# Two-layer post-norm transformer forward pass with gated FFNs and two mixers

A Trainium2 kernel in raw Bass, and a series of changes to it. Each change is traced through the code, then its result is given.

The kernel runs six phases in `ORDER` over 256 tokens of width 1024: four gated FFNs and two mixing phases, each followed by a residual layer norm. Every matmul over a weight unit is made of three passes over high and low parts; the scalar engine copies the high part and the vector engine subtracts to get the low part. The sync engine streams weight units through a raw ring of three slots, and the split units occupy a ring of six. An FFN has eleven hidden chunks: two written out, eight in a hardware loop of four pairs, and a last one interleaved with the norm. Counting semaphores such as `chunk_done`, `hid_ready`, `hidT_hi`, `hidT_lo` and `y_done` order the five engines, and each phase's base count is computed when the kernel is built.

## The inputs

The reference program's inputs, by name, type and shape:

~~~text
x: float32 [1, 256, 1024]
positions: int32 [1, 256]
ln_gain: float32 [2, 3, 1024]
ln_bias: float32 [2, 3, 1024]
ffn1_w_in: float32 [2, 1024, 5632]
ffn1_w_out: float32 [2, 2816, 1024]
ffn2_w_in: float32 [2, 1024, 5632]
ffn2_w_out: float32 [2, 2816, 1024]
ab_w_in: float32 [1, 1024, 2048]
ab_w_o: float32 [1, 1024, 1024]
diff_lambda: float32 [1, 4, 64]
diff_subln: float32 [1, 128]
pool_w: float32 [1, 4, 128, 128]
pool_scale: float32 [1, 512]
c_w_in: float32 [1, 1024, 4096]
c_w_o: float32 [1, 1024, 1024]
c_norm: float32 [1, 128]
hgrn_gamma: float32 [2, 1024]
~~~

## The kernel

This version passes the check below. Parts that the changes do not touch are left out, as marked.

~~~python
from contextlib import ExitStack
import concourse.bass as bass
from concourse import mybir
ALU = mybir.AluOpType
ACT = mybir.ActivationFunctionType
AX = mybir.AxisListType
F32 = mybir.dt.float32
F32R = mybir.dt.float32r
I32 = mybir.dt.int32
U8 = mybir.dt.uint8
P = 128
D = 1024
SEQ = 256
TT = SEQ // P
KB = D // P
D_FF = 2816
FC = 256
NC = D_FF // FC
NPAIR = (NC - 3) // 2
NH = NC + 1
HEADS_A = 4
POOLS = (2, 4, 8, 16)
UNIT = 2048
RAW = 3
RING = 6
LEVELS = (64, 32, 16, 8, 4, 2, 1)
NL = len(LEVELS)
N_DECAY = NL + 2
DEPTH = 2
ALPHA = (2 * DEPTH) ** 0.25
LN_EPS = 1e-5
LAMBDA_INIT = 0.2
SM_SCALE = 64 ** -0.5
TWO_PI_1, TWO_PI_2, TWO_PI_3 = 6.28125, 0.0019350051879882812, 3.019916050561733e-07
ROUND = 1.5 * 2.0 ** 23
NEG = -1e30
C_ID = 0
C_CAUSAL = C_ID + P
C_INVF = C_CAUSAL + P
C_BAND = C_INVF + 32
C_DECAY = C_BAND + 4 * 3 * P
C_MASK = C_DECAY + N_DECAY * P
C_END = C_MASK + NL * P
ORDER = ("F0", "AB", "F1", "F2", "C", "F3")
def build(nc, x, positions, ln_gain, ln_bias, ffn1_w_in, ffn1_w_out, ffn2_w_in, ffn2_w_out, ab_w_in, ab_w_o,
          diff_lambda, diff_subln, pool_w, pool_scale, c_w_in, c_w_o, c_norm, hgrn_gamma, consts, out):
    with ExitStack() as ctx:
        def sb(name, shape, dt=F32):
            return ctx.enter_context(nc.sbuf_tensor(name, shape, dt))
        def sem(name):
            return ctx.enter_context(nc.semaphore(name))
# ... lines 52 to 81 left out
        psum = ctx.enter_context(nc.psum_tensor("psum", [P, 8, 512], F32))
        bank = [psum[:, i] for i in (0, 1, 4, 5, 2, 3, 6, 7)]
        pair = [psum[:, 2 * i:2 * i + 2] for i in (0, 2, 1, 3)]
        Y = [bank[0:2], bank[2:4]]
        G = bank[4:6]
        T = bank[6:8]
        raw_landed = [sem(f"raw_landed{i}") for i in range(RAW)]
        hi_ready, lo_ready, unit_used = sem("hi_ready"), sem("lo_ready"), sem("unit_used")
        x_landed = [sem(f"x_landed{t}") for t in range(TT)]
        const_landed, gb_landed = sem("const_landed"), sem("gb_landed")
        chunk_done = [sem(f"chunk_done{t}") for t in range(TT)]
        silu_ready, hid_ready, hidT_done, hidT_hi, hidT_lo = (
            sem("silu_ready"), sem("hid_ready"), sem("hidT_done"), sem("hidT_hi_ready"), sem("hidT_lo_ready"))
# ... lines 95 to 98 left out
        S = {n: sem(n) for n in (
# ... lines 100 to 109 left out
        FFN_UNITS = 3 * NC
        AB_CHUNKS = (0, 1, 2, 3)
        OUT_UNITS = {"AB": (2, 3, 0, 1), "C": (0, 1, 2, 3)}
        GROUPS = 4
        SLOTS = [((0, 0), (1, 0), (0, 1), (1, 1))] + [((0, 0), (0, 1), (1, 0), (1, 1))] * (GROUPS - 1)
        C_CHUNKS = tuple((g, j) for g in range(GROUPS) for j in range(2))
# ... lines 116 to 121 left out
        N_UNITS = at
        AHEAD = 3
        FFN = {"F0": (0, ffn1_w_in, ffn1_w_out), "F1": (0, ffn2_w_in, ffn2_w_out),
               "F2": (1, ffn1_w_in, ffn1_w_out), "F3": (1, ffn2_w_in, ffn2_w_out)}
        NORMS = {"F0": (0, 0.5 / ALPHA), "AB": (1, 1.0 / ALPHA), "F1": (2, 0.5 / ALPHA),
                 "F2": (3, 0.5 / ALPHA), "C": (4, 1.0 / ALPHA), "F3": (5, 0.5 / ALPHA)}
        SILUS = {"F0": 0, "F1": 1, "F2": 2, "F3": 3}
        BEFORE_C = "F2" if "C" in ORDER else None
        BEFORE_AB = "F0" if "AB" in ORDER else None
# ... lines 131 to 136 left out
        for m, name in enumerate(ORDER):
# ... lines 138 to 141 left out
            for kind in kinds:
                if kind in "AO":
                    n_used += 1
                    used_by.append((unit_used, n_used, 4))
                elif kind == "B":
                    n_chunk += 1
                    used_by.append((chunk_done[TT - 1], n_chunk, 2))
                else:
                    used_by.append((y_done, 2 * (m + 1), 0))
        block = ctx.enter_context(nc.Block())
        def region(a, *shape):
            n = 1
            for s in shape:
                n *= s
            v = arena[:, a:a + n]
            if len(shape) == 2:
                v = v.rearrange("p (a b) -> p a b", a=shape[0])
            if len(shape) == 3:
                v = v.rearrange("p (a b c) -> p a b c", a=shape[0], b=shape[1])
            return v
        def tile_half(a, t):
            return a.rearrange("p (j t f) -> p j t f", j=2, t=TT)[:, :, t]
        kT = region(0, HEADS_A, SEQ)
        v_tok = region(1024, TT, 512)
        qk_rot = region(2048, 2, TT, 512)
        u_tok = region(2048, TT, 512)
        qT = region(4096, HEADS_A, SEQ)
# ... lines 169 to 202 left out
        LV = [pair[1], pair[3]]
        Y_MIX = {"AB": [bank[4:6], bank[0:2]], "C": [bank[4:6], bank[2:4]]}
        @block.sync
        def _(sp):
            def load_gate_up(n, n_static, w, kh, c):
                load_halves(n, n_static, w, kh, 2, 0, c)
            def load_halves(n, n_static, w, kh, parts, g0, c):
                if not (type(n) is int and n < RAW):
                    sp.wait_ge(lo_ready, n - RAW + 1)
                dst = raw[:, n_static % RAW].rearrange("p (k g f) -> p k g f", k=4, g=2)
                src = w.rearrange("(k p) (g f) -> p k g f", p=P, g=parts)
# ... lines 214 to 216 left out
            def load_rows(n, n_static, w, c):
                sp.wait_ge(lo_ready, n - RAW + 1)
                for k in range(2):
                    sp.dma_start(raw[:, n_static % RAW, k * D:(k + 1) * D], w[bass.ds((2 * c + k) * P, P), :]
                                 ).then_inc(raw_landed[n_static % RAW], 16)
            for name in ORDER:
                s0 = phases[name]
                if name in FFN:
# ... lines 225 to 228 left out
                    if s0 == 0:
                        sp.dma_start(x_tok[:, 1], x[0, P:2 * P]).then_inc(x_landed[1], 16)
                    for kh in range(2):
                        load_gate_up(s0 + 2 + kh, s0 + 2 + kh, wi, kh, 1)
# ... lines 233 to 244 left out
                else:
                    w_in, w_out, order = ((ab_w_in[0], ab_w_o[0], AB_CHUNKS) if name == "AB"
                                          else (c_w_in[0], c_w_o[0], C_CHUNKS))
                    for j, c in enumerate(order):
                        for kh in range(2):
                            n = s0 + 2 * j + kh
                            if name == "C":
                                load_halves(n, n, w_in, kh, 4, 2 * c[1], c[0])
                                continue
                            sp.wait_ge(lo_ready, n - RAW + 1)
                            for k in range(0, 4, 2):
                                sp.dma_start(
                                    raw[:, n % RAW, k * 512:(k + 2) * 512].rearrange("p (k f) -> p k f", k=2),
                                    w_in.rearrange("(k p) f -> p k f", p=P)[:, 4 * kh + k:4 * kh + k + 2,
                                                                            c * 512:(c + 1) * 512]
                                ).then_inc(raw_landed[n % RAW], 16)
                    for i, m in enumerate(OUT_UNITS[name]):
                        n = s0 + 2 * len(order) + i
                        load_rows(n, n, w_out, m)
            for t in range(TT):
                for h in range(2):
                    sp.wait_ge(x_ready, 4 * len(ORDER) - 3 + 2 * t + h)
                    sp.dma_start(out[0, t * P:(t + 1) * P, h * 512:(h + 1) * 512],
                                 x_tok[:, t, h * 512:(h + 1) * 512]).then_inc(out_stored, 16)
            sp.wait_ge(out_stored, 16 * 4)
        @block.scalar
        def _(act):
            steps = [0]
            def step(ins):
                steps[0] += 1
                ins.then_inc(act_step, 1)
                act.wait_ge(act_step, steps[0])
            def split_hi(n, i=None):
                slot, use = n % RAW, n // RAW
                if n >= N_UNITS:
                    return
                if i is None:
                    act.wait_ge(raw_landed[slot], 32 * (use + 1))
                    if n >= RING:
                        used, value, _ = used_by[n - RING]
                        act.wait_ge(used, value)
                else:
                    used, value, per_iteration = used_by[n - RING]
                    act.wait_ge(raw_landed[slot], i * (32 * RING // RAW) + 32 * (use + 1))
                    act.wait_ge(used, i * per_iteration + value)
                nc.scalar.copy(w_hi[:, n % RING], raw[:, slot]).then_inc(hi_ready, 1)
            def xT_split(m, t):
                for h in range(2):
                    act.wait_ge(xT_done, 4 * m + 2 * t + h + 1)
                    nc.scalar.copy(xT_hi[:, 4 * h:4 * h + 4, t * P:(t + 1) * P],
                                   T[h].rearrange("p (k f) -> p k f", k=4)).then_inc(xT_hi_ready, 1)
            def ffn_silu(name, t, c, g):
                act.wait_ge(chunk_done[t], c + (CHUNKS_BEFORE[name] + 1))
                nc.scalar.activation(ffn_tok[:, 0, t], g[:, 0:FC], ACT.Silu).then_inc(silu_ready, 1)
            def ffn_hidT(name, c, par):
                act.wait_ge(hidT_done, c + (SILUS[name] * NH + 1))
                nc.scalar.copy(hT_hi[:, par], T[0]).then_inc(hidT_hi, 1)
            def ffn(name, m):
                s0, hid = phases[name], 2 * SILUS[name] * NC
                if m:
                    xT_split(m, 0)
                split_hi(s0 + 3)
                ffn_silu(name, 0, 0, G[0])
                xT_split(m, 1)
                act.wait_ge(hid_ready, hid + 1)
                ffn_silu(name, 0, 1, G[1])
                split_hi(s0 + 4)
                ffn_silu(name, 1, 0, G[0])
                split_hi(s0 + 5)
                ffn_hidT(name, 0, 0)
                act.wait_ge(hid_ready, hid + 3)
                ffn_silu(name, 1, 1, G[1])
                split_hi(s0 + 6)
                split_hi(s0 + 7)
                ffn_hidT(name, 1, 1)
                if name == BEFORE_AB:
                    act.wait_ge(S["angles_ready"], 1)
                    nc.scalar.activation(sincos, ang[:, 4:6].rearrange("p a (t f) -> p a t f", t=TT), ACT.Sin
                                         ).then_inc(S["sincos_ready"], 1)
                    act.wait_ge(S["lambda_products"], 1)
                    nc.scalar.activation(lam[:, 2:4], lam[:, 0:2], ACT.Exp).then_inc(S["lambda_exps"], 1)
                if name == "F1" and BEFORE_C:
                    act.wait_ge(S["bound_args"], 1)
                    nc.scalar.activation(gam, gam, ACT.Exp).then_inc(S["bound_exps"], 1)
                with act.Fori(0, NPAIR) as i:
                    for par in range(2):
                        n, c = s0 + 8 + 3 * par, i * 2 + (2 + par)
                        for t in range(TT):
                            split_hi(n + t, i)
                            ffn_silu(name, t, c, G[t])
                        split_hi(n + 2, i)
                        ffn_hidT(name, c, par)
                n, c = s0 + FFN_UNITS - 1, NC - 1
                split_hi(n)
                split_hi(n + 1)
                for t in range(TT):
                    ffn_silu(name, t, c, G[t])
                    if t == 0:
                        split_hi(n + 2)
                    act.wait_ge(hidT_done, c + t + (SILUS[name] * NH + 1))
                    nc.scalar.copy(tile_half(hT_hi[:, 0], t), tile_half(T[0], t)).then_inc(hidT_hi, 1)
                    if t == 0:
                        split_hi(n + 3)
            def mix_ab(m):
                s0 = phases["AB"]
                k = CHUNKS_BEFORE["AB"]
# ... lines 351 to 355 left out
                split_hi(s0 + AHEAD + 4)
                act.wait_ge(chunk_done[0], k + 3)
                nc.scalar.copy(v_tok[:, 0], G[0]).then_inc(S["v_ready"], 1)
                for i in range(4):
                    act.wait_ge(S["qkT_done"], i + 1)
# ... lines 361 to 363 left out
                split_hi(s0 + AHEAD + 5)
                act.wait_ge(chunk_done[1], k + 3)
                nc.scalar.copy(v_tok[:, 1], G[1]).then_inc(S["v_ready"], 1)
                exps(0)
                exps(1)
# ... lines 369 to 409 left out
            def u_copy(t):
                act.wait_ge(chunk_done[t], CHUNKS_BEFORE["AB"] + 4)
                nc.scalar.copy(u_tok[:, t], G[t]).then_inc(S["u_ready"], 1)
            def wT_copy(it):
                t = it % 2
                act.wait_ge(S["weightsT_done"], it + 1)
                nc.scalar.copy(wT[t].rearrange("p h b f -> p (h b f)"), bank[2 * t][:, 0:2 * P * (t + 1)]
                               ).then_inc(S["weightsT_ready"], 1)
# ... lines 418 to 425 left out
            def mix_c(m):
# ... lines 427 to 429 left out
                for g in range(GROUPS):
                    par = g % 2
                    for slot, (j, t) in enumerate(SLOTS[g]):
# ... lines 433 to 435 left out
                        if g == 0 and slot == 3:
                            log_decay(g)
                            head_kqT(0)
                        act.wait_ge(chunk_done[t], k + 2 * g + j + 1)
                        src = G[j] if g == 0 else G[t]
                        if j == 0:
# ... lines 442 to 486 left out
            def log_decay(g):
                par = g % 2
                act.wait_ge(S["f_ready"], 2 * g + 2)
                step(nc.scalar.activation(logf, logf, ACT.Ln))
                if g >= 2:
                    act.wait_ge(S["exponents_done"], 4 * (g - 1))
                nc.scalar.copy(hT_hi[:, par].rearrange("p (t f) -> p t f", t=TT), logf).then_inc(S["logf_hi"], 1)
            def head_kqT(hd):
                act.wait_ge(S["kqT_done"], hd + 1)
                if hd >= 2:
                    act.wait_ge(S["levels_done"], 2 * hd - 2)
                nc.scalar.copy(kqT[:, hd % 2].rearrange("p a f -> p (a f)"), bank[0]).then_inc(S["kqT_ready"], 1)
            def head_exp(hd):
                act.wait_ge(S["exponents_done"], 2 * hd + 2)
# ... lines 501 to 506 left out
            def head_state(hd):
                act.wait_ge(S["klT_done"], hd + 1)
                nc.scalar.copy(klT, bank[0][:, 0:P]).then_inc(S["klT_ready"], 1)
                act.wait_ge(S["state_done"], hd + 1)
                nc.scalar.copy(state, bank[0][:, 0:P]).then_inc(S["state_ready"], 1)
            def head_squares(hd):
                act.wait_ge(S["head_done"], hd + 1)
                for t in range(TT):
                    col = 2 * (hd % 2) + t
                    nc.scalar.activation(bank[1][:, (2 + t) * P:(3 + t) * P], bank[1][:, t * P:(t + 1) * P],
                                         ACT.Square, accum_out=ssq[:, 0, col:col + 1]).then_inc(S["head_squares"], 1)
            def oT_split(p):
                act.wait_ge(S["headT_done"], p + 1)
                nc.scalar.activation(xT_hi[:, 2 * p:2 * p + 2].rearrange("p h f -> p (h f)"), bank[0], ACT.Copy,
                                     scale=cols[:, 1:2]).then_inc(S["headT_hi"], 1)
            act.dma_start(ident[:], consts[:, C_ID:C_ID + P]).then_inc(const_landed, 16)
            act.dma_start(x_tok[:, 0], x[0, 0:P]).then_inc(x_landed[0], 16)
            split_hi(0)
            xT_split(0, 0)
# ... lines 526 to 535 left out
        def _(dve):
            steps = [0]
            def step(ins):
                steps[0] += 1
                ins.then_inc(dve_step, 1)
                dve.wait_ge(dve_step, steps[0])
            def split_lo(n, i=None):
                if n >= N_UNITS:
                    return
                dve.wait_ge(hi_ready, n + 1 if i is None else i * RING + (n + 1))
                nc.vector.tensor_tensor(w_lo[:, n % RING], raw[:, n % RAW], w_hi[:, n % RING].bitcast(F32),
                                        ALU.subtract).then_inc(lo_ready, 1)
            def xT_split(m, t):
                for h in range(2):
                    dve.wait_ge(xT_hi_ready, 4 * m + 2 * t + h + 1)
                    dst = (slice(None), slice(4 * h, 4 * h + 4), slice(t * P, (t + 1) * P))
                    nc.vector.tensor_tensor(xT_lo[dst], T[h].rearrange("p (k f) -> p k f", k=4),
                                            xT_hi[dst].bitcast(F32), ALU.subtract).then_inc(xT_lo_ready, 1)
            def norm_stats(name, t):
                n, factor = NORMS[name]
                y = Y if name in FFN else Y_MIX[name]
                dve.wait_ge(y_done, 2 * n + t + 1)
                for h in range(2):
                    xs = x_tok[:, t, h * 512:(h + 1) * 512]
                    step(nc.vector.scalar_tensor_tensor(out=xs, in0=y[t][h], scalar=factor, in1=xs,
                                                        op0=ALU.mult, op1=ALU.add))
                    step(nc.vector.bn_stats(stats[:, t, h], xs))
                nc.vector.bn_aggr(mv[:, t], stats[:, t].rearrange("p a b -> p (a b)")).then_inc(var_ready, 1)
            def norm_gain(name, t):
                n = NORMS[name][0]
                dve.wait_ge(var_ready, 2 * n + t + 1)
                dve.wait_ge(gb_landed, 32 * (n + 1))
                for h in range(2):
                    xs = x_tok[:, t, h * 512:(h + 1) * 512]
                    ins = nc.vector.scalar_tensor_tensor(out=xs, in0=xs, scalar=mv[:, t, 0:1],
                                                         in1=ln_gb[:, 0, h * 512:(h + 1) * 512],
                                                         op0=ALU.subtract, op1=ALU.mult)
                step(ins)
            def norm_scale(name, t):
                n = NORMS[name][0]
                dve.wait_ge(rstd_ready, 2 * n + t + 1)
                for h in range(2):
                    xs = x_tok[:, t, h * 512:(h + 1) * 512]
                    nc.vector.scalar_tensor_tensor(out=xs, in0=xs, scalar=rstd[:, t:t + 1],
                                                   in1=ln_gb[:, 1, h * 512:(h + 1) * 512],
                                                   op0=ALU.mult, op1=ALU.add).then_inc(x_ready, 1)
            def norm(name, t):
                norm_stats(name, t)
                norm_gain(name, t)
                norm_scale(name, t)
            def ffn_hidden(name, t, g, nth, hid):
                dve.wait_ge(silu_ready, nth + (2 * SILUS[name] * NC + 1))
                nc.vector.tensor_tensor(hid, g[:, FC:2 * FC], ffn_tok[:, 0, t], ALU.mult).then_inc(hid_ready, 1)
            def ffn_hidT(name, c, par):
                dve.wait_ge(hidT_hi, c + (SILUS[name] * NH + 1))
                nc.vector.tensor_tensor(hT_lo[:, par], T[0], hT_hi[:, par].bitcast(F32),
                                        ALU.subtract).then_inc(hidT_lo, 1)
            def ffn(name, m):
                s0 = phases[name]
                if m:
                    xT_split(m, 0)
                else:
                    split_lo(s0 + 2)
                if m:
                    norm(ORDER[m - 1], 1)
                else:
                    split_lo(s0 + 3)
                ffn_hidden(name, 0, G[0], 0, ffn_tok[:, 1, 0])
                if m:
                    split_lo(s0 + 3)
                xT_split(m, 1)
                ffn_hidden(name, 0, G[1], 1, ffn_tok[:, 0, 0])
                split_lo(s0 + 4)
                if name == BEFORE_C:
                    lower_bound(0)
                ffn_hidden(name, 1, G[0], 2, ffn_tok[:, 1, 1])
                split_lo(s0 + 5)
                ffn_hidT(name, 0, 0)
                ffn_hidden(name, 1, G[1], 3, ffn_tok[:, 0, 1])
                if name == "F1" and BEFORE_C:
                    layer_c_tables()
                if name == BEFORE_C:
                    lower_bound(1)
                split_lo(s0 + 6)
                split_lo(s0 + 7)
                ffn_hidT(name, 1, 1)
                if name == BEFORE_AB:
                    rope_tables()
                if name == "F1" and BEFORE_C:
                    lower_bound_args()
                if name == BEFORE_C:
                    lower_bound(2)
                    lower_bound(3)
                with dve.Fori(0, NPAIR) as i:
                    for par in range(2):
                        n, c = s0 + 8 + 3 * par, i * 2 + (2 + par)
                        for t in range(TT):
                            split_lo(n + t, i)
                            ffn_hidden(name, t, G[t], c * 2 + t, ffn_tok[:, 1, t])
                        split_lo(n + 2, i)
                        ffn_hidT(name, c, par)
                n, c = s0 + FFN_UNITS - 1, NC - 1
                if name == BEFORE_AB:
                    head_constants()
                split_lo(n)
                split_lo(n + 1)
                ffn_hidden(name, 0, G[0], c * 2, ffn_tok[:, 1, 0])
                split_lo(n + 2)
                last_hidT(name, 0)
                split_lo(n + 3)
                norm_stats(name, 0)
                ffn_hidden(name, 1, G[1], c * 2 + 1, ffn_tok[:, 1, 1])
                norm_gain(name, 0)
                last_hidT(name, 1)
                norm_scale(name, 0)
            def last_hidT(name, t):
                dve.wait_ge(hidT_hi, NC + t + SILUS[name] * NH)
                nc.vector.tensor_tensor(tile_half(hT_lo[:, 0], t), tile_half(T[0], t),
                                        tile_half(hT_hi[:, 0], t).bitcast(F32), ALU.subtract).then_inc(hidT_lo, 1)
            def rope_tables():
                dve.wait_ge(S["ab_tables_landed"], 16 * 5)
# ... lines 657 to 680 left out
            def head_constants():
                dve.wait_ge(S["lambda_exps"], 1)
                step(nc.vector.tensor_tensor(lam[:, 4:5], lam[:, 3:4], lam[:, 2:3], ALU.subtract))
                step(nc.vector.tensor_scalar(lam[:, 5:6], lam[:, 4:5], LAMBDA_INIT, None, ALU.subtract))
                factor = (1.0 - LAMBDA_INIT) * P ** 0.5
                step(nc.vector.tensor_scalar(cols[:, 0:1], cols[:, 0:1], factor, None, ALU.mult))
            def rope(i, t):
                dve.wait_ge(chunk_done[t], CHUNKS_BEFORE["AB"] + i + 1)
                g = G[i].rearrange("p (h a f) -> p h a f", h=8, a=2)
                o = qk_rot[:, i, t].rearrange("p (h a f) -> p h a f", h=8, a=2)
# ... lines 691 to 700 left out
                nc.vector.tensor_tensor(o[:, :, 0], o[:, :, 0], tmp[:, :, 0], ALU.subtract)
                nc.vector.tensor_tensor(o[:, :, 1], o[:, :, 1], tmp[:, :, 1], ALU.add).then_inc(S["rope_done"], 1)
            def mix_ab(m):
                s0 = phases["AB"]
                xT_split(m, 0)
                norm(ORDER[m - 1], 1)
                split_lo(s0 + AHEAD)
                dve.wait_ge(S["sincos_ready"], 1)
                rope(0, 0)
                xT_split(m, 1)
                split_lo(s0 + AHEAD + 1)
                rope(1, 0)
                split_lo(s0 + AHEAD + 2)
                rope(0, 1)
                split_lo(s0 + AHEAD + 3)
                rope(1, 1)
                split_lo(s0 + AHEAD + 4)
                split_lo(s0 + AHEAD + 5)
                maxima(0)
                maxima(1)
                weights(0)
                weights(1)
                split_lo(s0 + AHEAD + 6)
                maxima(2)
                weights(2)
                split_lo(s0 + AHEAD + 7)
                maxima(3)
                weights(3)
                for g in range(4):
                    dve.wait_ge(S["poolT_hi"], 2 * (g // 2) + 2)
                    nc.vector.scalar_tensor_tensor(
                        out=xT_lo[:, 4 + g], in0=bank[4 + g // 2][:, (g % 2) * SEQ:(g % 2 + 1) * SEQ],
                        scalar=cols[:, 2 + g:3 + g], in1=xT_hi[:, 4 + g].bitcast(F32),
                        op0=ALU.mult, op1=ALU.subtract).then_inc(S["poolT_lo"], 1)
                split_lo(s0 + AHEAD + 8)
                split_lo(s0 + AHEAD + 9)
                for t in range(TT):
                    dve.wait_ge(S["o_rms"], t + 1)
                    nc.vector.tensor_tensor(o_tok[:, t].rearrange("p (h f) -> p h f", h=4),
                                            T[t].rearrange("p (h f) -> p h f", h=4),
                                            ssq[:, 1, 4 * t:4 * t + 4].unsqueeze(2).to_broadcast([P, 4, P]),
                                            ALU.mult).then_inc(S["o_ready"], 1)
                split_lo(s0 + AHEAD + 10)
                for t in range(TT):
                    dve.wait_ge(S["oT_hi"], t + 1)
                    nc.vector.scalar_tensor_tensor(
                        out=xT_lo[:, 0:4, t * P:(t + 1) * P], in0=bank[2 + t].rearrange("p (h f) -> p h f", h=4),
                        scalar=cols[:, 0:1], in1=xT_hi[:, 0:4, t * P:(t + 1) * P].bitcast(F32),
                        op0=ALU.mult, op1=ALU.subtract).then_inc(S["oT_lo"], 1)
                split_lo(s0 + AHEAD + 11)
                norm("AB", 0)
# ... lines 752 to 779 left out
            def layer_c_tables():
                dve.wait_ge(S["c_tables_landed"], 16)
                nc.vector.tensor_copy(decay[:], stage[:, 0:N_DECAY])
                step(nc.vector.tensor_copy(level_mask[:], stage[:, N_DECAY:]))
# ... lines 784 to 861 left out
            def logf_split(g):
                hi, lo = (a[:, g % 2].rearrange("p (t f) -> p t f", t=TT) for a in (hT_hi, hT_lo))
                dve.wait_ge(S["logf_hi"], g + 1)
                nc.vector.tensor_tensor(lo, logf, hi.bitcast(F32), ALU.subtract).then_inc(S["logf_lo"], 1)
# ... lines 866 to 925 left out
                if name == "AB":
                    mix_ab(m)
                elif name == "C":
                    mix_c(m)
                else:
                    ffn(name, m)
            norm(ORDER[-1], 1)
        @block.gpsimd
        def _(pool):
            steps = [0]
            def step(ins):
                steps[0] += 1
                ins.then_inc(pool_step, 1)
                pool.wait_ge(pool_step, steps[0])
            step(nc.gpsimd.memset(mhalf[:], -0.5))
            def load_gb(n):
                l, j = divmod(n, 3)
                for a, src in enumerate((ln_gain, ln_bias)):
                    pool.dma_start(ln_gb[:, a], src[l, j:j + 1].to_broadcast([P, D])).then_inc(gb_landed, 16)
            def norm(n):
                for t in range(TT):
                    pool.wait_ge(var_ready, 2 * n + t + 1)
                    step(nc.gpsimd.tensor_scalar(veps[:, t:t + 1], mv[:, t, 1:2], 1.0, LN_EPS / ALPHA ** 2,
                                                 ALU.mult, ALU.add))
                    nc.gpsimd.tensor_tensor(rstd[:, t:t + 1], veps[:, t:t + 1], mhalf[:, 0:1], ALU.pow
                                            ).then_inc(rstd_ready, 1)
# ... lines 952 to 968 left out
            for n, name in enumerate(ORDER):
# ... lines 970 to 987 left out
                norm(n)
                pool.wait_ge(x_ready, 4 * (n + 1))
                if n + 1 < len(ORDER) and ORDER[n + 1] in FFN:
                    load_gb(n + 1)
# ... lines 992 to 998 left out
        def _(pe):
            def xT(m, t):
                for h in range(2):
                    if m:
                        pe.wait_ge(x_ready, 4 * (m - 1) + 2 * t + h + 1)
                    elif h == 0:
                        pe.wait_ge(x_landed[t], 16)
                    if t:
                        pe.wait_ge(xT_lo_ready, 4 * m + h + 1)
                    for k in range(4):
                        ins = nc.tensor.transpose(T[h][:, k * P:(k + 1) * P],
                                                  x_tok[:, t, (4 * h + k) * P:(4 * h + k + 1) * P], ident[:])
                    ins.then_inc(xT_done, 1)
            def three_passes(dst, a_hi, a_lo, b_hi, b_lo, first, last):
                nc.tensor.matmul(dst, a_hi, b_hi, start=first, stop=False)
                nc.tensor.matmul(dst, a_hi, b_lo, start=False, stop=False)
                return nc.tensor.matmul(dst, a_lo, b_hi, start=False, stop=last)
            FIRST, SECOND = range(4), range(4, KB)
            def project(n, i, t, g, blocks=range(KB)):
                for kh in range(2):
                    kks = [kk for kk in blocks if kk // 4 == kh]
                    if not kks:
                        continue
                    pe.wait_ge(lo_ready, n + kh + 1 if i is None else i * RING + (n + kh + 1))
                    slot = (n + kh) % RING
                    for kk in kks:
                        k, ts = kk % 4, slice(t * P, (t + 1) * P)
                        ins = three_passes(g, xT_hi[:, kk, ts], xT_lo[:, kk, ts],
                                           w_hi[:, slot, k * 512:(k + 1) * 512], w_lo[:, slot, k * 512:(k + 1) * 512],
                                           kk == 0, kk == KB - 1)
                    if kk == KB - 1:
                        ins.then_inc(chunk_done[t], 1)
                    elif t == TT - 1 and kk == 3:
                        ins.then_inc(unit_used, 1)
            def first_chunks(m, n):
                if m == 0:
                    xT(0, 0)
                pe.wait_ge(xT_lo_ready, 4 * m + 2)
                project(n, None, 0, G[0])
                project(n + 2, None, 0, G[1], FIRST)
                xT(m, 1)
                project(n + 2, None, 0, G[1], SECOND)
                pe.wait_ge(xT_lo_ready, 4 * m + 4)
            def rows(n, i, t, a_hi, a_lo, first, last, free, y=Y, ks=(0, 1)):
                pe.wait_ge(lo_ready, n + 1 if i is None else i * RING + (n + 1))
                slot = n % RING
                for k in ks:
                    for h in range(2):
                        cs = slice(k * D + h * 512, k * D + (h + 1) * 512)
                        ins = three_passes(y[t][h], a_hi(k), a_lo(k), w_hi[:, slot, cs], w_lo[:, slot, cs],
                                           first and k == 0, last and k == 1)
                if free and not last and 1 in ks:
                    ins.then_inc(unit_used, 1)
                return ins
            def down(name, n, i, c, par, t, first, last, ks=(0, 1)):
                if t == 0 or last_chunk(c):
                    pe.wait_ge(hidT_lo, c + (SILUS[name] * NH + 1) + (t if last_chunk(c) else 0))
                o = t * P
                ins = rows(n, i, t, lambda k: hT_hi[:, par, k * SEQ + o:k * SEQ + o + P],
                           lambda k: hT_lo[:, par, k * SEQ + o:k * SEQ + o + P], first, last, t == TT - 1, ks=ks)
                if last and 1 in ks:
                    ins.then_inc(y_done, 1)
            def last_chunk(c):
                return type(c) is int and c == NC - 1
            def hidden_T(name, readings, tiles=(0, 1)):
                for t, (nth, src) in zip(tiles, readings):
                    pe.wait_ge(hid_ready, nth + (2 * SILUS[name] * NC + 1))
                    for j in range(2):
                        ins = nc.tensor.transpose(T[0][:, j * SEQ + t * P:j * SEQ + (t + 1) * P],
                                                  src[:, j * P:(j + 1) * P], ident[:])
                ins.then_inc(hidT_done, 1)
            def ffn(name, m):
                s0, hid = phases[name], 2 * SILUS[name] * NC
                first_chunks(m, s0)
                pe.wait_ge(hid_ready, hid + 1)
                project(s0, None, 1, G[0])
                pe.wait_ge(hid_ready, hid + 2)
                project(s0 + 2, None, 1, G[1], FIRST)
                hidden_T(name, ((0, ffn_tok[:, 1, 0]), (2, ffn_tok[:, 1, 1])))
                project(s0 + 2, None, 1, G[1], SECOND)
                for t in range(TT):
                    down(name, s0 + 4, None, 0, 0, t, True, False)
                hidden_T(name, ((1, ffn_tok[:, 0, 0]), (3, ffn_tok[:, 0, 1])))
                with pe.Fori(0, NPAIR) as i:
                    for par in range(2):
                        n, c = s0 + 5 + 3 * par, i * 2 + (2 + par)
                        for t in range(TT):
                            pe.wait_ge(hid_ready, c * 2 + (hid - 1 + t))
                            project(n, i, t, G[t])
                        for t in range(TT):
                            down(name, n + 2, i, c - 1, (1 + par) % 2, t, False, False)
                        hidden_T(name, ((c * 2, ffn_tok[:, 1, 0]), (c * 2 + 1, ffn_tok[:, 1, 1])))
                a, c = s0 + FFN_UNITS - 4, NC - 1
                pe.wait_ge(hid_ready, c * 2 + (hid - 1))
                project(a, None, 0, G[0])
                pe.wait_ge(hid_ready, c * 2 + hid)
                project(a, None, 1, G[1], FIRST)
                down(name, a + 2, None, c - 1, 1, 0, False, False, (0,))
                hidden_T(name, ((c * 2, ffn_tok[:, 1, 0]),), (0,))
                down(name, a + 2, None, c - 1, 1, 0, False, False, (1,))
                down(name, a + 3, None, c, 0, 0, False, True)
                project(a, None, 1, G[1], SECOND)
                down(name, a + 2, None, c - 1, 1, 1, False, False, (0,))
                hidden_T(name, ((c * 2 + 1, ffn_tok[:, 1, 1]),), (1,))
                down(name, a + 2, None, c - 1, 1, 1, False, False, (1,))
                down(name, a + 3, None, c, 0, 1, False, True, (0,))
                if m + 1 < len(ORDER):
                    xT(m + 1, 0)
                down(name, a + 3, None, c, 0, 1, False, True, (1,))
            def mix_ab(m):
                s0 = phases["AB"]
                u0 = s0 + 2 * len(AB_CHUNKS)
                def scores(it):
                    hp, t = it // 2, it % 2
                    if it >= 2:
# ... lines 1114 to 1133 left out
                        hs = slice((2 * hp + h) * P, (2 * hp + h + 1) * P)
                        for kb in range(t + 1):
                            ins = nc.tensor.matmul(T[t][:, hs], wT[t][:, h, kb], v_tok[:, kb, hs],
                                                   start=kb == 0, stop=kb == t)
                    if hp == 1:
                        ins.then_inc(S["o_done"], 1)
                def out_rows(t, i, ks=(0, 1)):
                    j = OUT_UNITS["AB"][i]
                    ts = slice(t * P, (t + 1) * P)
                    return rows(u0 + i, None, t, lambda k: xT_hi[:, 2 * j + k, ts], lambda k: xT_lo[:, 2 * j + k, ts],
                                i == 0, i == 3, t == TT - 1, Y_MIX["AB"], ks)
                first_chunks(m, s0)
                for j in range(2):
                    pe.wait_ge(S["rope_done"], j + 1)
                    project(s0 + 2 * j, None, 1, G[j])
                pe.wait_ge(S["rope_done"], 3)
                project(s0 + 4, None, 0, G[0])
# ... lines 1151 to 1198 left out
                                                  o_tok[:, t, h * P:(h + 1) * P], ident[:])
                    ins.then_inc(S["oT_done"], 1)
                    if t == 0:
                        out_rows(1, 1, (0,))
                pe.wait_ge(S["oT_lo"], 1)
                out_rows(0, 2)
                out_rows(0, 3).then_inc(y_done, 1)
                out_rows(1, 1, (1,))
                pe.wait_ge(S["oT_lo"], 2)
                out_rows(1, 2)
                out_rows(1, 3, (0,))
                if m + 1 < len(ORDER):
                    xT(m + 1, 0)
                out_rows(1, 3, (1,)).then_inc(y_done, 1)
            def mix_c(m):
                s0 = phases["C"]
                first_chunks(m, s0)
                for g in range(GROUPS):
                    for slot, (j, t) in enumerate(SLOTS[g]):
                        if g == 0:
# ... lines 1219 to 1266 left out
                head_levels(7)
                head_outputs(7)
                out_rows(u0, 1, 0)
                out_rows(u0, 1, 1, (0,))
                head_oT(3)
                out_rows(u0, 1, 1, (1,))
                out_rows(u0, 0, 3).then_inc(y_done, 1)
                out_rows(u0, 1, 2)
                out_rows(u0, 1, 3, (0,))
                if m + 1 < len(ORDER):
                    xT(m + 1, 0)
                out_rows(u0, 1, 3, (1,)).then_inc(y_done, 1)
            def out_rows(u0, t, j, ks=(0, 1)):
                pe.wait_ge(S["headT_lo"], j + 1)
                if t == 0 and j == 0:
                    pe.wait_ge(S["gate_ready"], 2 * GROUPS)
                ts = slice(t * P, (t + 1) * P)
                return rows(u0 + j, None, t, lambda k: xT_hi[:, 2 * j + k, ts], lambda k: xT_lo[:, 2 * j + k, ts],
                            j == 0, j == 3, t == TT - 1, Y_MIX["C"], ks)
            def head_kqT(hd):
                g, hs = hd // 2, slice((hd % 2) * P, (hd % 2 + 1) * P)
                pe.wait_ge(S["q_ready"], 2 * g + 2)
                pe.wait_ge(S["f_ready"], 2 * g + 2)
                if hd == 7:
                    pe.wait_ge(S["headT_lo"], 2)
                elif hd >= 2:
                    pe.wait_ge(S["state_ready"], hd - 1)
                elif hd == 1:
                    pe.wait_ge(S["kqT_ready"], 1)
                for a, src in enumerate((k_tok, q_tok)):
                    for t in range(TT):
                        ins = nc.tensor.transpose(bank[0][:, (2 * a + t) * P:(2 * a + t + 1) * P], src[:, t, hs],
                                                  ident[:])
                ins.then_inc(S["kqT_done"], 1)
# ... lines 1301 to 1343 left out
            def head_oT(p):
                pe.wait_ge(S["head_ready"], 4 * p + 4)
                last_read, count = ((S["state_ready"], 6), (S["headT_lo"], 1), (S["kqT_ready"], 8),
                                    (S["state_ready"], 8))[p]
                pe.wait_ge(last_read, count)
                for h in range(2):
                    hh = 2 * p + h
                    for t in range(TT):
                        ins = nc.tensor.transpose(bank[0][:, (2 * h + t) * P:(2 * h + t + 1) * P],
                                                  o_half[hh // 4][:, t, (hh % 4) * P:(hh % 4 + 1) * P], ident[:])
                ins.then_inc(S["headT_done"], 1)
# ... lines 1355 to 1388 left out
_INS = ["x", "positions", "ln_gain", "ln_bias", "ffn1_w_in", "ffn1_w_out", "ffn2_w_in", "ffn2_w_out", "ab_w_in",
        "ab_w_o", "diff_lambda", "diff_subln", "pool_w", "pool_scale", "c_w_in", "c_w_o", "c_norm", "hgrn_gamma"]
def kernel(**inputs):
# ... lines 1392 to 1396 left out
    for name in _INS:
        a = np.ascontiguousarray(inputs[name])
        arrays[f"in_{name}"] = a
        args.append(nc.dram_tensor(f"in_{name}", a.shape, mybir.dt.from_np(a.dtype), kind="ExternalInput").ap())
    arrays["shape_constants"] = shape_constants()
    args.append(nc.dram_tensor("shape_constants", (P, C_END), F32, kind="ExternalInput").ap())
    args.append(nc.dram_tensor("out_x", (1, SEQ, D), F32, kind="ExternalOutput").ap())
# ... lines 1404 to 1407 left out
~~~

## The check

Each version is built for the chip and then run in the instruction-level simulator with its race detector on. The run must end, and the outputs must be finite and agree with the reference within bounds. A version can fail by a data race (a PSUM bank conflict among them), a semaphore race, a deadlock, NaN or inf, wrong values, a read of memory that it has not written, or a refusal by the build. The simulator fills memory that was never written with NaN and refuses most reads of bytes that still belong to an earlier tile.

## Change 1, to the kernel above

~~~diff
--- before.py
+++ after.py
@@ -18,6 +18,7 @@
 NC = D_FF // FC
 NPAIR = (NC - 3) // 2
 NH = NC + 1
+N_HIDDEN_T = 4
 HEADS_A = 4
 POOLS = (2, 4, 8, 16)
 UNIT = 2048
@@ -85,6 +86,7 @@
         Y = [bank[0:2], bank[2:4]]
         G = bank[4:6]
         T = bank[6:8]
+        hid_T = ffn_tok[:, 1].rearrange("p j f -> p (j f)")
         raw_landed = [sem(f"raw_landed{i}") for i in range(RAW)]
         hi_ready, lo_ready, unit_used = sem("hi_ready"), sem("lo_ready"), sem("unit_used")
         x_landed = [sem(f"x_landed{t}") for t in range(TT)]
@@ -297,8 +299,11 @@
                 act.wait_ge(chunk_done[t], c + (CHUNKS_BEFORE[name] + 1))
                 nc.scalar.activation(ffn_tok[:, 0, t], g[:, 0:FC], ACT.Silu).then_inc(silu_ready, 1)
             def ffn_hidT(name, c, par):
-                act.wait_ge(hidT_done, c + (SILUS[name] * NH + 1))
+                act.wait_ge(hidT_done, c + (SILUS[name] * N_HIDDEN_T + 1))
                 nc.scalar.copy(hT_hi[:, par], T[0]).then_inc(hidT_hi, 1)
+            def ffn_hid_hi(name, c, par):
+                act.wait_ge(hid_ready, c * 2 + (2 * SILUS[name] * NC + 2))
+                nc.scalar.copy(hT_hi[:, par], hid_T).then_inc(hidT_hi, 1)
             def ffn(name, m):
                 s0, hid = phases[name], 2 * SILUS[name] * NC
                 if m:
@@ -333,7 +338,7 @@
                             split_hi(n + t, i)
                             ffn_silu(name, t, c, G[t])
                         split_hi(n + 2, i)
-                        ffn_hidT(name, c, par)
+                        ffn_hid_hi(name, c, par)
                 n, c = s0 + FFN_UNITS - 1, NC - 1
                 split_hi(n)
                 split_hi(n + 1)
@@ -341,7 +346,7 @@
                     ffn_silu(name, t, c, G[t])
                     if t == 0:
                         split_hi(n + 2)
-                    act.wait_ge(hidT_done, c + t + (SILUS[name] * NH + 1))
+                    act.wait_ge(hidT_done, 2 + t + (SILUS[name] * N_HIDDEN_T + 1))
                     nc.scalar.copy(tile_half(hT_hi[:, 0], t), tile_half(T[0], t)).then_inc(hidT_hi, 1)
                     if t == 0:
                         split_hi(n + 3)
@@ -586,9 +591,9 @@
             def ffn_hidden(name, t, g, nth, hid):
                 dve.wait_ge(silu_ready, nth + (2 * SILUS[name] * NC + 1))
                 nc.vector.tensor_tensor(hid, g[:, FC:2 * FC], ffn_tok[:, 0, t], ALU.mult).then_inc(hid_ready, 1)
-            def ffn_hidT(name, c, par):
+            def ffn_hidT(name, c, par, hid=T[0]):
                 dve.wait_ge(hidT_hi, c + (SILUS[name] * NH + 1))
-                nc.vector.tensor_tensor(hT_lo[:, par], T[0], hT_hi[:, par].bitcast(F32),
+                nc.vector.tensor_tensor(hT_lo[:, par], hid, hT_hi[:, par].bitcast(F32),
                                         ALU.subtract).then_inc(hidT_lo, 1)
             def ffn(name, m):
                 s0 = phases[name]
@@ -631,14 +636,16 @@
                         n, c = s0 + 8 + 3 * par, i * 2 + (2 + par)
                         for t in range(TT):
                             split_lo(n + t, i)
+                            dve.wait_ge(hidT_lo, c + SILUS[name] * NH)
                             ffn_hidden(name, t, G[t], c * 2 + t, ffn_tok[:, 1, t])
                         split_lo(n + 2, i)
-                        ffn_hidT(name, c, par)
+                        ffn_hidT(name, c, par, hid_T)
                 n, c = s0 + FFN_UNITS - 1, NC - 1
                 if name == BEFORE_AB:
                     head_constants()
                 split_lo(n)
                 split_lo(n + 1)
+                dve.wait_ge(hidT_lo, c + SILUS[name] * NH)
                 ffn_hidden(name, 0, G[0], c * 2, ffn_tok[:, 1, 0])
                 split_lo(n + 2)
                 last_hidT(name, 0)
@@ -1030,6 +1037,21 @@
                         ins.then_inc(chunk_done[t], 1)
                     elif t == TT - 1 and kk == 3:
                         ins.then_inc(unit_used, 1)
+            def project_T(n, i, j):
+                for kh in range(2):
+                    pe.wait_ge(lo_ready, i * RING + (n + kh + 1))
+                    slot = (n + kh) % RING
+                    for k in range(4):
+                        kk = 4 * kh + k
+                        for g in range(2):
+                            cs = slice(k * 512 + g * FC + j * P, k * 512 + g * FC + (j + 1) * P)
+                            ins = three_passes(G[j][:, g * SEQ:(g + 1) * SEQ], w_hi[:, slot, cs], w_lo[:, slot, cs],
+                                               xT_hi[:, kk], xT_lo[:, kk], kk == 0 and g == 0,
+                                               kk == KB - 1 and g == 1)
+                    if kh == 1:
+                        ins.then_inc(chunk_done[j], 1)
+                    elif j == 1:
+                        ins.then_inc(unit_used, 1)
             def first_chunks(m, n):
                 if m == 0:
                     xT(0, 0)
@@ -1082,12 +1104,11 @@
                 with pe.Fori(0, NPAIR) as i:
                     for par in range(2):
                         n, c = s0 + 5 + 3 * par, i * 2 + (2 + par)
-                        for t in range(TT):
-                            pe.wait_ge(hid_ready, c * 2 + (hid - 1 + t))
-                            project(n, i, t, G[t])
+                        for j in range(2):
+                            pe.wait_ge(hid_ready, c * 2 + (hid - 1 + j))
+                            project_T(n, i, j)
                         for t in range(TT):
                             down(name, n + 2, i, c - 1, (1 + par) % 2, t, False, False)
-                        hidden_T(name, ((c * 2, ffn_tok[:, 1, 0]), (c * 2 + 1, ffn_tok[:, 1, 1])))
                 a, c = s0 + FFN_UNITS - 4, NC - 1
                 pe.wait_ge(hid_ready, c * 2 + (hid - 1))
                 project(a, None, 0, G[0])
~~~

In the looped FFN chunks the change computes the projection transposed with project_T, drops hidden_T there, and splits the hidden values from hid_T in SBUF. Two things are to be checked: whether both halves of G[j] accumulate correctly with start set only on the g == 0 half, and whether every reuse of hid_T and hT_hi follows the last read of the previous contents.

`project_T` writes gate and up into columns 0-255 and 256-511 of `G[j]`, one 2 KiB bank. Of its 48 matmuls only the first has start set, by `kk == 0 and g == 0`. The Trainium skill's PSUM page says that such a matmul clears the written-bits of the whole bank in the quadrants it writes, and that a later matmul overwrites where the bit is clear and adds where it is set. All 128 partitions are written, so the first `g == 1` matmul overwrites and the others add. `chunk_done[j]` sits on the last matmul.

`ffn_hidden` rewrites half of `hid_T` after `dve.wait_ge(hidT_lo, c + SILUS[name] * NH)`. Chunk c-1's subtraction sets that value, having itself waited for the scalar copy, so both readers are done; for chunk 2 the earlier reader is chunk 0's `hidden_T`, which precedes chunk 1's on the tensor queue and so that chain too. The same wait precedes chunk 10.

`hT_hi[:, par]` for chunk c replaces chunk c-2. `ffn_hid_hi` needs chunk c's hidden halves, hence its `chunk_done`; `down` of c-2 stands before that `project_T`, and matmuls complete in program order. The same `hidT_lo` wait covers the subtraction of c-2.

Verdict: it passes the check.

Result: the version passed the check.

## Change 2, on top of change 1

~~~diff
--- before.py
+++ after.py
@@ -346,7 +346,7 @@
                     ffn_silu(name, t, c, G[t])
                     if t == 0:
                         split_hi(n + 2)
-                    act.wait_ge(hidT_done, 2 + t + (SILUS[name] * N_HIDDEN_T + 1))
+                    act.wait_ge(hidT_done, c + t + (SILUS[name] * NH + 1))
                     nc.scalar.copy(tile_half(hT_hi[:, 0], t), tile_half(T[0], t)).then_inc(hidT_hi, 1)
                     if t == 0:
                         split_hi(n + 3)
~~~

The change makes the scalar engine's two waits on hidT_done in the final FFN chunk count by c and NH instead of by N_HIDDEN_T. Two things are to be checked: whether the increments hidden_T makes reach the awaited hidT_done values in every FFN phase, and whether each copy from T[0] into hT_hi starts only after its own tile's transposes have finished.

`hidden_T` adds one to `hidT_done` per call. A phase calls it four times: for chunk 0, for chunk 1, and once for each token tile of chunk 10. The loop makes no call. With `c` = 10, `NH` = 12 and `SILUS["F0"]` = 0, the first new wait in `F0` asks for 11, while the phase can supply only 4. The later phases ask for 11 + 12s against a running total of 4(s + 1), so none is reachable.

The tile order is not endangered: tile 0's transposes bring the third increment and tile 1's the fourth, and both waits ask for more. The copies are never early; they never start.

In `F0` the circle closes at tile 0. The scalar engine waits for `hidT_done` 11 with the count at 3, so `hidT_hi` stays at 10. The vector engine in `last_hidT` waits for `hidT_hi` 11, so `hidT_lo` stays at 10. The tensor engine in `down(name, a + 3, None, c, 0, 0, False, True)` waits for `hidT_lo` 11, and the fourth `hidden_T` call is queued behind it. Nothing can move.

Verdict: it deadlocks.

Result: the version deadlocked.

~~~text
DeadlockException: Deadlock detected!
simulate(): machine quiescent with 18 timeline(s) still parked — deadlock:
  core 0 I-1788: parked on SemWait { wait: SyncWait { sync_type: semaphore, id: 115, ant_name: Some("hidT_hi_ready"), wait_mode: sem_ge_imm, wait_value: Some(11), wait_reg: None }, receive_overhead_ns: 7 }
  core 0 I-1790: parked on DeviceAcquire { device: Engine { engine: DVE, component: WAIT_STAGE }, role: OTHER, parts: DeviceParts { mask: 65535, mode: 0 } }
  core 0 I-1792: parked on DeviceAcquire { device: Engine { engine: DVE, component: WAIT_STAGE }, role: OTHER, parts: DeviceParts { mask: 65535, mode: 0 } }
  core 0 I-1794: parked on DeviceAcquire { device: Engine { engine: DVE, component: WAIT_STAGE }, role: OTHER, parts: DeviceParts { mask: 65535, mode: 0 } }
[cut]
~~~

## Change 3, to the kernel above

~~~diff
--- before.py
+++ after.py
@@ -147,7 +147,7 @@
                     n_chunk += 1
                     used_by.append((chunk_done[TT - 1], n_chunk, 2))
                 else:
-                    used_by.append((y_done, 2 * (m + 1), 0))
+                    used_by.append((y_done, 4 * (m + 1), 0))
         block = ctx.enter_context(nc.Block())
         def region(a, *shape):
             n = 1
@@ -554,8 +554,8 @@
             def norm_stats(name, t):
                 n, factor = NORMS[name]
                 y = Y if name in FFN else Y_MIX[name]
-                dve.wait_ge(y_done, 2 * n + t + 1)
                 for h in range(2):
+                    dve.wait_ge(y_done, 4 * n + 2 * t + h + 1)
                     xs = x_tok[:, t, h * 512:(h + 1) * 512]
                     step(nc.vector.scalar_tensor_tensor(out=xs, in0=y[t][h], scalar=factor, in1=xs,
                                                         op0=ALU.mult, op1=ALU.add))
@@ -1039,25 +1039,24 @@
                 xT(m, 1)
                 project(n + 2, None, 0, G[1], SECOND)
                 pe.wait_ge(xT_lo_ready, 4 * m + 4)
-            def rows(n, i, t, a_hi, a_lo, first, last, free, y=Y, ks=(0, 1)):
+            def rows(n, i, t, a_hi, a_lo, first, last, free, y=Y, ks=(0, 1), hs=(0, 1)):
                 pe.wait_ge(lo_ready, n + 1 if i is None else i * RING + (n + 1))
                 slot = n % RING
-                for k in ks:
-                    for h in range(2):
-                        cs = slice(k * D + h * 512, k * D + (h + 1) * 512)
-                        ins = three_passes(y[t][h], a_hi(k), a_lo(k), w_hi[:, slot, cs], w_lo[:, slot, cs],
-                                           first and k == 0, last and k == 1)
+                order = [(k, h) for h in hs for k in range(2)] if last else [(k, h) for k in ks for h in range(2)]
+                for k, h in order:
+                    cs = slice(k * D + h * 512, k * D + (h + 1) * 512)
+                    ins = three_passes(y[t][h], a_hi(k), a_lo(k), w_hi[:, slot, cs], w_lo[:, slot, cs],
+                                       first and k == 0, last and k == 1)
+                    if last and k == 1:
+                        ins.then_inc(y_done, 1)
                 if free and not last and 1 in ks:
                     ins.then_inc(unit_used, 1)
-                return ins
-            def down(name, n, i, c, par, t, first, last, ks=(0, 1)):
+            def down(name, n, i, c, par, t, first, last, ks=(0, 1), hs=(0, 1)):
                 if t == 0 or last_chunk(c):
                     pe.wait_ge(hidT_lo, c + (SILUS[name] * NH + 1) + (t if last_chunk(c) else 0))
                 o = t * P
-                ins = rows(n, i, t, lambda k: hT_hi[:, par, k * SEQ + o:k * SEQ + o + P],
-                           lambda k: hT_lo[:, par, k * SEQ + o:k * SEQ + o + P], first, last, t == TT - 1, ks=ks)
-                if last and 1 in ks:
-                    ins.then_inc(y_done, 1)
+                rows(n, i, t, lambda k: hT_hi[:, par, k * SEQ + o:k * SEQ + o + P],
+                     lambda k: hT_lo[:, par, k * SEQ + o:k * SEQ + o + P], first, last, t == TT - 1, ks=ks, hs=hs)
             def last_chunk(c):
                 return type(c) is int and c == NC - 1
             def hidden_T(name, readings, tiles=(0, 1)):
@@ -1101,10 +1100,10 @@
                 down(name, a + 2, None, c - 1, 1, 1, False, False, (0,))
                 hidden_T(name, ((c * 2 + 1, ffn_tok[:, 1, 1]),), (1,))
                 down(name, a + 2, None, c - 1, 1, 1, False, False, (1,))
-                down(name, a + 3, None, c, 0, 1, False, True, (0,))
+                down(name, a + 3, None, c, 0, 1, False, True, hs=(0,))
                 if m + 1 < len(ORDER):
                     xT(m + 1, 0)
-                down(name, a + 3, None, c, 0, 1, False, True, (1,))
+                down(name, a + 3, None, c, 0, 1, False, True, hs=(1,))
             def mix_ab(m):
                 s0 = phases["AB"]
                 u0 = s0 + 2 * len(AB_CHUNKS)
@@ -1137,11 +1136,11 @@
                                                    start=kb == 0, stop=kb == t)
                     if hp == 1:
                         ins.then_inc(S["o_done"], 1)
-                def out_rows(t, i, ks=(0, 1)):
+                def out_rows(t, i, ks=(0, 1), hs=(0, 1)):
                     j = OUT_UNITS["AB"][i]
                     ts = slice(t * P, (t + 1) * P)
-                    return rows(u0 + i, None, t, lambda k: xT_hi[:, 2 * j + k, ts], lambda k: xT_lo[:, 2 * j + k, ts],
-                                i == 0, i == 3, t == TT - 1, Y_MIX["AB"], ks)
+                    rows(u0 + i, None, t, lambda k: xT_hi[:, 2 * j + k, ts], lambda k: xT_lo[:, 2 * j + k, ts],
+                         i == 0, i == 3, t == TT - 1, Y_MIX["AB"], ks, hs)
                 first_chunks(m, s0)
                 for j in range(2):
                     pe.wait_ge(S["rope_done"], j + 1)
@@ -1202,14 +1201,14 @@
                         out_rows(1, 1, (0,))
                 pe.wait_ge(S["oT_lo"], 1)
                 out_rows(0, 2)
-                out_rows(0, 3).then_inc(y_done, 1)
+                out_rows(0, 3)
                 out_rows(1, 1, (1,))
                 pe.wait_ge(S["oT_lo"], 2)
                 out_rows(1, 2)
-                out_rows(1, 3, (0,))
+                out_rows(1, 3, hs=(0,))
                 if m + 1 < len(ORDER):
                     xT(m + 1, 0)
-                out_rows(1, 3, (1,)).then_inc(y_done, 1)
+                out_rows(1, 3, hs=(1,))
             def mix_c(m):
                 s0 = phases["C"]
                 first_chunks(m, s0)
@@ -1270,19 +1269,19 @@
                 out_rows(u0, 1, 1, (0,))
                 head_oT(3)
                 out_rows(u0, 1, 1, (1,))
-                out_rows(u0, 0, 3).then_inc(y_done, 1)
+                out_rows(u0, 0, 3)
                 out_rows(u0, 1, 2)
-                out_rows(u0, 1, 3, (0,))
+                out_rows(u0, 1, 3, hs=(0,))
                 if m + 1 < len(ORDER):
                     xT(m + 1, 0)
-                out_rows(u0, 1, 3, (1,)).then_inc(y_done, 1)
-            def out_rows(u0, t, j, ks=(0, 1)):
+                out_rows(u0, 1, 3, hs=(1,))
+            def out_rows(u0, t, j, ks=(0, 1), hs=(0, 1)):
                 pe.wait_ge(S["headT_lo"], j + 1)
                 if t == 0 and j == 0:
                     pe.wait_ge(S["gate_ready"], 2 * GROUPS)
                 ts = slice(t * P, (t + 1) * P)
-                return rows(u0 + j, None, t, lambda k: xT_hi[:, 2 * j + k, ts], lambda k: xT_lo[:, 2 * j + k, ts],
-                            j == 0, j == 3, t == TT - 1, Y_MIX["C"], ks)
+                rows(u0 + j, None, t, lambda k: xT_hi[:, 2 * j + k, ts], lambda k: xT_lo[:, 2 * j + k, ts],
+                     j == 0, j == 3, t == TT - 1, Y_MIX["C"], ks, hs)
             def head_kqT(hd):
                 g, hs = hd // 2, slice((hd % 2) * P, (hd % 2 + 1) * P)
                 pe.wait_ge(S["q_ready"], 2 * g + 2)
~~~

The change finishes each phase's last output unit one column half at a time, increments y_done per half, and lets norm_stats wait for each half. Two things are to be checked: whether every y_done wait, including those in used_by, matches four increments per phase, and whether each y[t][h] holds its complete sum when its increment fires under the new loop order.

In `rows`, `last` makes the order `[(k, h) for h in hs for k in range(2)]`, and each `k == 1` step adds one to `y_done`. An FFN phase calls `down` on its last unit once for tile 0 with both halves, then for tile 1 with `hs=(0,)` and `hs=(1,)`: four increments, in the order tile 0 halves 0 and 1, tile 1 halves 0 and 1. `out_rows` does the same in `AB` and `C`. The index in `NORMS` equals the place in `ORDER`, so `4 * n + 2 * t + h + 1` names exactly each increment. `4 * (m + 1)` in `used_by` is the phase's fourth, after which the last unit has no reader left.

For one half, both `k` steps of three passes run before the increment, which rides on the sixth matmul. All earlier units for that tile stand before it in the queue, and the Trainium skill's TensorE page says matmuls complete in program order. The sum is complete.

`y[t][0]` and `y[t][1]` are separate banks, so reading one while the other accumulates does not collide.

Verdict: it passes the check.

Result: the version passed the check.

## Change 4, on top of change 1

~~~diff
--- before.py
+++ after.py
@@ -636,10 +636,9 @@
                         n, c = s0 + 8 + 3 * par, i * 2 + (2 + par)
                         for t in range(TT):
                             split_lo(n + t, i)
-                            dve.wait_ge(hidT_lo, c + SILUS[name] * NH)
                             ffn_hidden(name, t, G[t], c * 2 + t, ffn_tok[:, 1, t])
                         split_lo(n + 2, i)
-                        ffn_hidT(name, c, par, hid_T)
+                        ffn_hidT(name, c, par)
                 n, c = s0 + FFN_UNITS - 1, NC - 1
                 if name == BEFORE_AB:
                     head_constants()
~~~

The change removes the looped wait on hidT_lo and has the looped ffn_hidT subtract hT_hi from its default T[0] rather than from hid_T. Two things are to be checked: whether ffn_tok[:, 1, t] is rewritten only after ffn_hid_hi has copied hid_T, and whether T[0] holds the same chunk's hidden values from which hT_hi was copied.

`ffn_hid_hi` copies `hid_T` and raises `hidT_hi` to `c + 1` above the phase base. The vector engine's `ffn_hidT` for chunk c waits for that count, and chunk c+1's `ffn_hidden` follows on the same queue. The rewrite of `ffn_tok[:, 1, t]` therefore comes after the copy. The subtraction no longer reads `hid_T`, so no vector read needs protecting there either.

`T[0]` is filled by `hidden_T`. Before the loop its last call is `hidden_T(name, ((1, ffn_tok[:, 0, 0]), (3, ffn_tok[:, 0, 1])))`, chunk 1. The loop contains no `hidden_T`, and the next call belongs to chunk 10. Through chunks 2 to 9 `T[0]` keeps chunk 1's values, while `hT_hi` is copied from `hid_T` and holds chunk c.

So `hT_lo` becomes chunk 1 minus the high part of chunk c, and high plus low is chunk 1's hidden activations. `down` multiplies that sum by `w_hi` of chunk c's output rows. Eight of eleven chunks contribute the wrong product in every FFN phase, with every access ordered, so the output is finite and wrong.

Verdict: it gives wrong values.

Result: the version gave wrong values.

~~~text
output 0 (1, 256, 1024): relative error 3.160e-01 (under 2e-2 is asked for); farthest at (0, 173, 773): 1.6361249685287476 for 0.08029603958129883
~~~

## Change 5, on top of change 3

~~~diff
--- before.py
+++ after.py
@@ -159,6 +159,9 @@
             if len(shape) == 3:
                 v = v.rearrange("p (a b c) -> p a b c", a=shape[0], b=shape[1])
             return v
+        def columns(parts):
+            w = D // parts
+            return [slice(i * w, (i + 1) * w) for i in range(parts)]
         def tile_half(a, t):
             return a.rearrange("p (j t f) -> p j t f", j=2, t=TT)[:, :, t]
         kT = region(0, HEADS_A, SEQ)
@@ -261,12 +264,13 @@
                     for i, m in enumerate(OUT_UNITS[name]):
                         n = s0 + 2 * len(order) + i
                         load_rows(n, n, w_out, m)
-            for t in range(TT):
-                for h in range(2):
-                    sp.wait_ge(x_ready, 4 * len(ORDER) - 3 + 2 * t + h)
-                    sp.dma_start(out[0, t * P:(t + 1) * P, h * 512:(h + 1) * 512],
-                                 x_tok[:, t, h * 512:(h + 1) * 512]).then_inc(out_stored, 16)
-            sp.wait_ge(out_stored, 16 * 4)
+            scaled = 4 * len(ORDER) - 4
+            for t, parts in ((0, 2), (1, 4)):
+                for cs in columns(parts):
+                    scaled += 1
+                    sp.wait_ge(x_ready, scaled)
+                    sp.dma_start(out[0, t * P:(t + 1) * P, cs], x_tok[:, t, cs]).then_inc(out_stored, 16)
+            sp.wait_ge(out_stored, 16 * 6)
         @block.scalar
         def _(act):
             steps = [0]
@@ -560,7 +564,13 @@
                     step(nc.vector.scalar_tensor_tensor(out=xs, in0=y[t][h], scalar=factor, in1=xs,
                                                         op0=ALU.mult, op1=ALU.add))
                     step(nc.vector.bn_stats(stats[:, t, h], xs))
-                nc.vector.bn_aggr(mv[:, t], stats[:, t].rearrange("p a b -> p (a b)")).then_inc(var_ready, 1)
+                step(nc.vector.bn_aggr(mv[:, t], stats[:, t].rearrange("p a b -> p (a b)")))
+                nc.vector.tensor_scalar(veps[:, t:t + 1], mv[:, t, 1:2], 1.0, LN_EPS / ALPHA ** 2, ALU.mult, ALU.add
+                                        ).then_inc(var_ready, 1)
+            def final_norm(name, t):
+                norm_stats(name, t)
+                norm_gain(name, t)
+                norm_scale(name, t, columns(4))
             def norm_gain(name, t):
                 n = NORMS[name][0]
                 dve.wait_ge(var_ready, 2 * n + t + 1)
@@ -571,14 +581,12 @@
                                                          in1=ln_gb[:, 0, h * 512:(h + 1) * 512],
                                                          op0=ALU.subtract, op1=ALU.mult)
                 step(ins)
-            def norm_scale(name, t):
+            def norm_scale(name, t, parts=columns(2)):
                 n = NORMS[name][0]
                 dve.wait_ge(rstd_ready, 2 * n + t + 1)
-                for h in range(2):
-                    xs = x_tok[:, t, h * 512:(h + 1) * 512]
-                    nc.vector.scalar_tensor_tensor(out=xs, in0=xs, scalar=rstd[:, t:t + 1],
-                                                   in1=ln_gb[:, 1, h * 512:(h + 1) * 512],
-                                                   op0=ALU.mult, op1=ALU.add).then_inc(x_ready, 1)
+                for cs in parts:
+                    nc.vector.scalar_tensor_tensor(out=x_tok[:, t, cs], in0=x_tok[:, t, cs], scalar=rstd[:, t:t + 1],
+                                                   in1=ln_gb[:, 1, cs], op0=ALU.mult, op1=ALU.add).then_inc(x_ready, 1)
             def norm(name, t):
                 norm_stats(name, t)
                 norm_gain(name, t)
@@ -929,7 +937,7 @@
                     mix_c(m)
                 else:
                     ffn(name, m)
-            norm(ORDER[-1], 1)
+            final_norm(ORDER[-1], 1)
         @block.gpsimd
         def _(pool):
             steps = [0]
~~~

The change scales and stores the last token tile in four column pieces, and adds a vector-engine computation of veps at the end of norm_stats. Two things are to be checked: whether the x_ready values awaited before the six stores match the increments of norm_scale, and whether the accesses to veps by norm_stats and the Pool engine's norm are ordered by var_ready and rstd_ready.

`scaled` starts at 4 * 6 - 4 = 20, which is five phases of two tiles with two increments each. In `F3`, `norm_scale(name, 0)` uses `columns(2)` and brings `x_ready` to 21 and 22; `final_norm` passes `columns(4)` for tile 1 and brings 23 to 26. The stores wait for 21, 22, then 23 to 26, in the same column order with pieces of 512 and then 256. The closing wait of `16 * 6` matches six stores. The Pool engine's last `x_ready` wait, 24, is also reached.

`norm_stats` waits through `step` for `bn_aggr`, writes `veps[:, t:t + 1]`, and attaches `var_ready` to that write. The Pool engine's `norm` waits for `2 * n + t + 1`, then writes the same column from the same `mv` with the same constants, so the value is unchanged; `step` separates this from the `pow`.

The `pow` raises `rstd_ready`, for which the vector engine waits in `norm_scale` before the next phase's `norm_stats` can rewrite that column. Write, rewrite, read and next write are thus chained.

Verdict: it passes the check.

Result: the version passed the check.
